# A change to a kernel

A Trainium2 kernel in raw Bass. Each change is traced through the code before it is run; then its result is given, and at the end why.

## The inputs

From the reference program:

~~~python
D_MODEL = 1024
BATCH = 1
SEQ = 256
DEPTH = 2
DEC_BATCH = 8
DEC_SEQ = 1
PAST_LEN = 2048
PAGE_SIZE = 128
N_EVEN = (DEPTH + 1) // 2
N_ODD = DEPTH // 2
GLA_HEADS = 4
GLA_DV = D_MODEL // 2 // GLA_HEADS
GLA_DK = GLA_DV // 2
GLA_KW = GLA_HEADS * GLA_DK
GLA_VW = GLA_HEADS * GLA_DV
GLA_GATE_RANK = 16
GLA_TAU = 16.0
GLA_CHUNK = 16
CONV_CH = D_MODEL // 2
CONV_WIDTH = 31
IN0_SIZES = (GLA_KW, GLA_KW, GLA_VW, GLA_VW, GLA_GATE_RANK, 2 * CONV_CH)
IN0_WIDTH = sum(IN0_SIZES)
MIX0_WIDTH = GLA_VW + CONV_CH
POOL_WINDOWS = (2, 4, 8, 16)
POOL_GROUPS = len(POOL_WINDOWS)
POOL_GC = D_MODEL // POOL_GROUPS
POOL_BUF = max(POOL_WINDOWS) - 1
MOE_GROUPS = 4
MOE_EXPERTS = 4
MOE_TOPK = 2
MOE_FF = 512
ALPHA = (2 * DEPTH) ** 0.25
BETA = (8 * DEPTH) ** -0.25
LN_EPS = 1e-5
kernel_name = "hybrid_gla_conformer_pool_hmoe_step"
~~~

The reference program's inputs, by name, type and shape:

~~~text
x_prompt: float32 [1, 256, 1024]
x_sample: float32 [8, 1, 1024]
state_gla: float32 [1, 8, 4, 64, 128]
state_conv: float32 [1, 8, 30, 512]
state_pool: float32 [1, 8, 15, 1024]
c_prompt: float32 [1, 1024]
c_sample: float32 [8, 1024]
w_ada: float32 [2, 2, 1024, 3072]
b_ada: float32 [2, 2, 3072]
ln_g: float32 [2, 2, 1024]
ln_b: float32 [2, 2, 1024]
w_in_even: float32 [1, 1024, 2576]
w_a2: float32 [1, 16, 256]
b_a: float32 [1, 256]
gla_norm_g: float32 [1, 512]
conv_w: float32 [1, 31, 512]
conv_b: float32 [1, 512]
conv_ln_g: float32 [1, 512]
conv_ln_b: float32 [1, 512]
w_out_even: float32 [1, 1024, 1024]
w_grp_pool: float32 [1, 4, 256, 256]
pool_scale: float32 [1, 1024]
w_out_odd: float32 [1, 1024, 1024]
w_coarse: float32 [2, 1024, 4]
b_coarse: float32 [2, 4]
w_fine: float32 [2, 4, 1024, 4]
b_fine: float32 [2, 4, 4]
w_gate: float32 [2, 4, 4, 1024, 512]
w_up: float32 [2, 4, 4, 1024, 512]
w_down: float32 [2, 4, 4, 512, 1024]
~~~

## The kernel

This version passes the check below. Parts that the changes do not touch are left out, as marked.

~~~python
from contextlib import ExitStack
import numpy as np
import concourse.bass as bass
from concourse import mybir
F32 = mybir.dt.float32
I32 = mybir.dt.int32
ALU = mybir.AluOpType
ACT = mybir.ActivationFunctionType
AX_X = mybir.AxisListType.X
P = 128
D = 1024
KD = D // P
SEQ = 256
NS = 8
T = SEQ + NS
TT = 3
# ... lines 17 to 21 left out
WINDOWS = (2, 4, 8, 16)
EXPERTS = 16
FF = 512
# ... lines 25 to 30 stand in the diff
TAU = 16.0
LEVELS = 7
NONE = 8192.0
FAR = 1e30
ADA_UNITS = 6
V_LNG, V_LNB, V_BA, V_GN, V_CB, V_CLG, V_CLB, V_PS, V_CW = 96, 128, 160, 162, 166, 170, 174, 178, 186
V_ALL = V_CW + TAPS * CC
# ... lines 38 to 44 stand in the diff
K_VALID = K_SELC + 2 * NS
K_DESC = K_VALID + TT
K_ALL = K_DESC + 4
# ... lines 48 to 51 left out
RING = 6
U_OO = U_PRE + 3 * 16
MOE_BASE = [U_PRE, U_OO + 2]
def shape_constants():
    k = np.zeros((P, K_ALL), np.float32)
    i = np.arange(P)
    k[:, K_ID:K_ID + P] = np.eye(P)
    k[:, K_ONE:K_ONE + P] = 1.0
    k[:, K_TRI:K_TRI + P] = i[:, None] < i[None, :]
    k[:, K_MASK:K_MASK + P] = np.eye(P)
    for lv in range(LEVELS):
# ... lines 63 to 69 stand in the diff
        k[b, K_SELB + C * b:K_SELB + C * (b + 1)] = 1.0
        for j in range(PBUF):
            for w, win in enumerate(WINDOWS):
                k[b * PBUF + j, K_SELP + NS * w + b] = float(j >= PBUF - (win - 1))
# ... lines 74 to 77 left out
    k[:, K_DESC:K_DESC + 4] = np.arange(4, 0, -1)
    return k
class Steps:
    def __init__(self, eng, sem):
        self.eng, self.sem, self.value, self.done = eng, sem, {}, []
    def __call__(self, ins, signal=None):
        s = self.sem if signal is None else signal
        ins.then_inc(s, 1)
        self.value[s.name] = self.value.get(s.name, 0) + 1
        self.done.append((s, self.value[s.name]))
        return ins
    def sync(self, back=0):
        if len(self.done) > back:
            self.eng.wait_ge(*self.done[-1 - back])
def build(nc, I, O):
    with ExitStack() as ctx:
        def sb(name, shape, dt=F32):
            return ctx.enter_context(nc.sbuf_tensor(name, shape, dt))
        def sem(name):
            return ctx.enter_context(nc.semaphore(name))
        ring = sb("ring", [P, RING, 4096])
        con = sb("con", [P, K_ALL])
        vec = sb("vec", [P, V_ALL])
        x = sb("x", [P, KD, T])
        h = sb("h", [P, KD, T])
        t1 = sb("t1", [P, KD, T])
        t2 = sb("t2", [P, KD, T])
        acc = sb("acc", [P, KD, T])
        htm = sb("htm", [P, TT, D])
        stat = sb("stat", [P, T])
        ada = sb("ada", [P, 4, 24, 9])
# ... lines 109 to 122 stand in the diff
        v_ = part(4 * T).rearrange("p (a t) -> p a t", t=T)
        g_ = part(4 * T).rearrange("p (a t) -> p a t", t=T)
# ... lines 125 to 129 left out
        hf, t1f, t2f, af = (b[:, :, :].rearrange("p k t -> p (k t)") for b in (h, t1, t2, acc))
        dE = t1f[:, 0:4 * SEQ]
        qt = hf[:, 0:4 * SEQ].rearrange("p (a t) -> p a t", a=2)
        kt = hf[:, 4 * SEQ:8 * SEQ].rearrange("p (a t) -> p a t", a=2)
        att = t2f[:, 0:HEADS * 3 * P].rearrange("p (h b t) -> p h b t", h=HEADS, b=3)
        kltm = t2f[:, HEADS * (SEQ + P):HEADS * (SEQ + 2 * P)].rearrange("p (a n) -> p a n", a=4)
        vtm = af[:, 0:2 * FF].rearrange("p (a n) -> p a n", a=2)
        vstm = af[:, 2 * FF:3 * FF]
        cs = af[:, 0:2 * D].rearrange("p (a n) -> p a n", a=2)
        conv_prod = part(2 * FF).rearrange("p (a n) -> p a n", a=2)
        wrep = part(FF)
# ... lines 141 to 150 stand in the diff
        pb = part(KD * PW).rearrange("p (k t) -> p k t", k=KD)
        wgrp = part(4 * 2 * SEQ).rearrange("p (g c n) -> p g c n", g=4, c=2)
# ... lines 153 to 194 stand in the diff
        s_mix1 = sem("mixer1_small_in")
        unit_in = [sem(f"slot_filled{i}") for i in range(RING)]
        s_out = sem("stored")
        act_n, dve_n, pool_n = sem("act_steps"), sem("dve_steps"), sem("pool_steps")
        ev = {}
        def E(name):
            if name not in ev:
                ev[name] = sem(name)
# ... lines 203 to 213 left out
        def unit_ready(pe, u):
            pe.wait_ge(unit_in[u % RING], 16 * (u // RING + 1))
        def slot(u, m):
            return ring[:, u % RING, :].rearrange("p (k n) -> p k n", k=m)
        def bcast(ap, shape):
            return ap.broadcast_to(shape)
# ... lines 220 to 224 left out
        for s in (0, ):
            stream += [ksplit(I["w_ada"][s // 2, s % 2][:, FF * n:FF * (n + 1)]) for n in range(ADA_UNITS)]
        stream += [ksplit(w_in[:, a:a + FF]) for a in (0, zcols["ug"], zcols["ua"], zcols["v"], zcols["g"])]
        for s in (1, 2):
            stream += [ksplit(I["w_ada"][s // 2, s % 2][:, FF * n:FF * (n + 1)]) for n in range(ADA_UNITS)]
# ... lines 230 to 240 stand in the diff
                                 (V_CLG, 1, 74, "conv_ln_g"), (V_CLB, 1, 78, "conv_ln_b"),
                                 (V_PS, 1, 82, "pool_scale"), (V_CW, 2, 0, "conv_w")):
# ... lines 243 to 248 left out
        Z_BY = ["d" if nm in ("la", "ua") else "a" for nm, _ in Z_TILES]
# ... lines 250 to 254 left out
        def _(sp):
            sp.dma_start(con[:, :], I["shape_constants"]).then_inc(s_con, 16)
            sp.dma_start(cs[0:1, 0, :], I["c_prompt"]).then_inc(s_c, 16)
            sp.dma_start(cs[1:9, 0, :], I["c_sample"]).then_inc(s_c, 16)
            sp.wait_ge(s_rows, 16 * N_ROWS)
            sp.wait_ge(s_x, 32)
            for u, src in enumerate(stream):
                if u >= RING:
                    unit_free(sp, u - RING)
                sp.dma_start(ring[:, u % RING, :].rearrange("p (k n) -> p k n", k=KD), src)\
                    .then_inc(unit_in[u % RING], 16)
# ... lines 266 to 271 left out
            def fill_first_two(l, free):
                for n in range(RING):
                    free[n]()
                    u = MOE_BASE[l] + n
# ... lines 276 to 289 stand in the diff
            fill_rest(0)
            chunks14 = sp.value_load(tab[0][0:1, EXPERTS - 1:EXPERTS], min_val=1, max_val=MAXCH)
# ... lines 292 to 303 stand in the diff
            fill_rest(1)
        @block.tensor
        def _(pe):
            mm, tr = nc.tensor.matmul, nc.tensor.transpose
            def ada_unit(s, n):
# ... lines 309 to 314 left out
                w = slot(u, KD)
                for m in range(4):
                    for k in range(KD):
                        c0 = 9 * (4 * n + m)
# ... lines 319 to 340 left out
            def routing(l):
                for t in range(TT):
                    n = min(P, T - t * P)
                    o = bank[6][0:n, 20 * t:20 * t + 20]
                    for k in range(KD):
                        mm(o, h[:, k, t * P:t * P + n], wr[:, l, k, :], start=(k == 0), stop=False)
                    last = mm(o, ones[0:1, 0:n], br[0:1, l, :], start=False, stop=True)
                last.then_inc(E("route_logits"), 1)
            def ranks(l):
                pe.wait_ge(E("route_mask"), l + 1)
                for t in range(TT + 1):
                    o = bank[7][:, EXPERTS * t:EXPERTS * (t + 1)]
                    n = min(t + 1, TT)
                    for i in range(n):
                        last = mm(o, tri if i == t else ones, mask[:, i, :], start=(i == 0), stop=(i == n - 1))
# ... lines 356 to 434 stand in the diff
                o = (0, 96, 186)[i]
                last = tr(bank[6][:, o:o + n], rowsA[0:n, i, :], ident[0:n, 0:n])
            last.then_inc(E("vec_tr"), 1)
            pe.wait_ge(E("silu_c"), 1)
            for k in range(KD):
                last = tr(bank[5][:, 9 * k:9 * k + 9], cs[0:9, 0, P * k:P * (k + 1)], ident[0:9, 0:9])
# ... lines 441 to 484 left out
            for s in range(LEVELS + 2):
# ... lines 486 to 491 left out
                for hd in range(HEADS):
                    o, r = bank[2 * (s % 2) + hd % 2], slice(DK * (hd % 2), DK * (hd % 2 + 1))
                    for tt in range(n):
                        tq = tt if s <= LEVELS else 1
                        c0 = P * (n * (hd // 2) + tt)
# ... lines 497 to 537 left out
            for hd in range(HEADS):
                r = slice(DK * (hd % 2), DK * (hd % 2 + 1))
                for b in range(NS):
                    c0 = NS * (hd // 2) + b
# ... lines 542 to 570 left out
            def projection(name, u, src):
                for m in range(KD):
# ... lines 573 to 580 left out
                    last.then_inc(E(name + "_done"), 1)
# ... lines 582 to 608 left out
            for m in range(KD):
                g, hf = m // 2, m % 2
# ... lines 611 to 628 left out
        def _(act):
            fn = nc.scalar.activation
            A = Steps(act, act_n)
            def copy(dst, src, signal=None, scale=1.0):
                return A(fn(dst, src, ACT.Copy, scale=scale), signal)
            for _, r, c, src in VEC_ROWS:
                act.dma_start(rowsA[r:r + src.shape[0], c, :], src).then_inc(s_rows, 16)
            act.dma_start(htm[:, 0:2, :], I["x_prompt"][0].rearrange("(t p) d -> p t d", p=P)).then_inc(s_x, 16)
            act.wait_ge(E("htm_zeroed"), 1)
            act.dma_start(htm[0:NS, 2, :], I["x_sample"][:, 0, :]).then_inc(s_x, 16)
# ... lines 639 to 714 left out
            def token_major(use, dst):
                for t in range(TT):
                    n = min(P, T - t * P)
                    act.wait_ge(E("tm_tr"), 6 * use + 2 * t + 1)
                    copy(dst[0:n, t, 0:512], bank[2 * t][0:n, :], E("tm_a"))
            def routing(l):
                act.wait_ge(E("route_logits"), l + 1)
                act.wait_ge(E("logits_zeroed"), l + 1)
                for t in range(TT):
                    n = min(P, T - t * P)
                    copy(lg[0:n, t, :], bank[6][0:n, 20 * t:20 * t + 20])
                A.sync()
                copy(cnt[:, 0:1], con[:, 0:1], E("route_lg"))
                act.wait_ge(E("route_d1"), l + 1)
                A(fn(small[1], small[0], ACT.Exp), E("route_e1"))
                act.wait_ge(E("route_d2"), l + 1)
# ... lines 731 to 751 stand in the diff
            token_major(0, htm)
            moe(0)
            layer_norm(1)
            act.wait_ge(E("pool_rows_tr"), 1)
            for i in range(2):
                copy(prow[0:PBUF + NS, 512 * i:512 * (i + 1)], bank[4 + i][0:PBUF + NS, :], E("prow_copied"))
            for m in range(KD):
                act.wait_ge(E("grp_done"), m + 1)
                A(fn(t2[:, m, :], bank[m % 4][:, 0:T], ACT.Identity, scale=vec[:, V_PS + m:V_PS + m + 1]),
# ... lines 761 to 768 left out
        def _(dve):
            v = nc.vector
            S = Steps(dve, dve_n)
            def tt(out, a, b, op, signal=None):
                return S(v.tensor_tensor(out, a, b, op), signal)
            def ts(out, a, s1, s2, op0, op1, signal=None):
                return S(v.tensor_scalar(out, a, s1, s2, op0, op1), signal)
            def stt(out, a, s, b, op0, op1, signal=None):
                return S(v.scalar_tensor_tensor(out=out, in0=a, scalar=s, in1=b, op0=op0, op1=op1), signal)
            def one_op(out, a, s1, op, signal=None):
                return S(v.tensor_scalar(out, a, s1, None, op), signal)
# ... lines 780 to 887 left out
            def level_copy(s):
                dve.wait_ge(E("level_done"), s + 1)
                S.sync()
                for r in range(2):
                    sig = E("level_copied") if r else None
# ... lines 893 to 933 left out
            flat = t1[:, 0:4, :].rearrange("p a t -> p (a t)")
# ... lines 935 to 967 left out
            def projected(name, s):
                for m in range(KD):
                    dve.wait_ge(E(name + "_done"), m + 1)
# ... lines 971 to 989 left out
            def routing(l):
# ... lines 991 to 1044 left out
                for i, b in enumerate((b1, b2)):
                    for t in range(TT):
                        tt(pick[i][:, t].rearrange("p (g e) -> p g e", g=4), grp[:, t].unsqueeze(2).broadcast_to([P, 4, 4]),
                           b[:, t].unsqueeze(1).broadcast_to([P, 4, 4]), ALU.mult)
                S.sync()
                tt(mask, pick[0], pick[1], ALU.add)
                S.sync()
                tt(mask, mask, con[:, K_VALID:K_VALID + TT].unsqueeze(2).broadcast_to([P, TT, EXPERTS]), ALU.mult,
                   E("route_mask"))
                dve.wait_ge(E("route_ranks"), l + 1)
                S(v.tensor_copy(rank, bank[7][:, 0:TT * EXPERTS].rearrange("p (t n) -> p t n", t=TT)))
                S(v.tensor_copy(cnt, bank[7][:, TT * EXPERTS:(TT + 1) * EXPERTS]), E("rank_copied"))
                S.sync()
                ts(nch, cnt, float(C), 1.0, ALU.is_gt, ALU.add)
# ... lines 1059 to 1149 stand in the diff
                    residual(2 * l + 1, f, acc[:, f, :])
                residual_samples(E("ln_r"))
# ... lines 1152 to 1154 left out
            token_major(0, htm)
# ... lines 1156 to 1194 left out
        def _(pool):
# ... lines 1196 to 1202 left out
            pool.dma_start(wa2[0:16, :], I["w_a2"][0]).then_inc(s_small, 16)
# ... lines 1204 to 1231 left out
            store(O[3][0, 0], conv_rows[0:HIST, :])
            store(O[6][0, :, HIST - 1, :], conv_rows[HIST:HIST + NS, :])
            pool.wait_ge(s_out, 16 * stores[0])
# ... lines 1235 to 1258 stand in the diff
            pool.dma_start(pbuf[0:NS * PBUF, :], I["state_pool"][0].rearrange("b j d -> (b j) d")).then_inc(s_hist, 16)
            pool.wait_ge(E("prow_copied"), 2)
            store(O[4][0, 0], prow[0:PBUF, :])
            store(O[7][0, :, PBUF - 1, :], prow[PBUF:PBUF + NS, :])
# ... lines 1263 to 1291 left out
~~~

## The check

Each version is built for the chip and then run in the instruction-level simulator with its race detector on. The run must end, and the outputs must be finite and agree with the reference within bounds. A version can fail by a data race, a semaphore race, a deadlock, NaN or inf, wrong values, a read of memory that it has not written, or a refusal by the build. The simulator fills memory that was never written with NaN and refuses most reads of bytes that still belong to an earlier tile.

## Change 1, to the kernel above

~~~diff
--- before.py
+++ after.py
@@ -25,6 +25,8 @@
 KF = FF // P
 C = 64
 WIDE = 96
+HS = 2 * T
+HGW = HS + C
 MAXCH = EXPERTS + (2 * T) // C + 1
 ALPHA = (2 * 2) ** 0.25
 EPS = 1e-5
@@ -38,7 +40,10 @@
 K_ID, K_ONE, K_TRI = 0, 128, 256
 K_MASK = 384
 K_IOTA = K_MASK + 8 * 128
-K_RCNT = K_IOTA + C
+K_SLOT = K_IOTA + HS
+K_BASE = K_SLOT + C
+K_TOK = K_BASE + MAXCH + 2
+K_RCNT = K_TOK + TT
 K_SELB = K_RCNT + 4 * SEQ
 K_SELP = K_SELB + NS * C
 K_SELC = K_SELP + 4 * NS
@@ -63,7 +68,12 @@
         b = 2 ** lv
         s, t = i[:, None] // b, i[None, :] // b
         k[:, K_MASK + P * (lv + 1):K_MASK + P * (lv + 2)] = (t == s + 1) & (s % 2 == 0)
-    k[:, K_IOTA:K_IOTA + C] = np.arange(C)
+    k[:, K_IOTA:K_IOTA + HS] = np.arange(HS)
+    k[:, K_SLOT:K_SLOT + C] = np.arange(C) - C
+    k[:, K_BASE:K_BASE + MAXCH + 2] = C * np.arange(MAXCH + 2)
+    for t in range(TT):
+        k[:, K_TOK + t] = t * P + i + 1
+    k[NS:, K_TOK + 2] = 0.0
     for w, win in enumerate(WINDOWS):
         k[:, K_RCNT + SEQ * w:K_RCNT + SEQ * (w + 1)] = 1.0 / np.minimum(win, np.arange(SEQ) + 1)
     for b in range(NS):
@@ -109,14 +119,14 @@
         cT = sb("cT", [P, KD * 9 + WIDE - 9])
         wr = sb("wr", [P, 2, KD, 20])
         br = sb("br", [1, 2, 20])
-        work = sb("work", [P, 9728])
+        work = sb("work", [P, 9152])
         used = [0]
         def part(cols, restart=None):
             if restart is not None:
                 used[0] = restart
             a = used[0]
             used[0] += cols
-            assert used[0] <= 9728, used[0]
+            assert used[0] <= 9152, used[0]
             return work[:, a:a + cols]
         q_ = part(2 * T, 0).rearrange("p (a t) -> p a t", t=T)
         k_ = part(2 * T).rearrange("p (a t) -> p a t", t=T)
@@ -141,10 +151,10 @@
         alr = stat[:, :]
         asmp = part(2 * NS).rearrange("p (a t) -> p a t", a=2)
         gfin = part(2 * DV).rearrange("p (a n) -> p a n", a=2)
-        conv_rows = part(FF)
+        conv_rows = conv_prod[:, 0, :]
         ysmp = part(CC * NS).rearrange("p (c b) -> p c b", c=CC)
-        wa2 = part(SEQ)
-        walr = part(KD * 16).rearrange("p (k n) -> p k n", k=KD)
+        wa2 = t2f[:, 1536:1536 + SEQ]
+        walr = t2f[:, 1536 + SEQ:1536 + SEQ + KD * 16].rearrange("p (k n) -> p k n", k=KD)
         state = htm[:, 0:2, :].rearrange("p a (b n) -> p (a b) n", n=2 * DV)
         PW = 16 + SEQ
         pa = part(KD * PW, 0).rearrange("p (k t) -> p k t", k=KD)
@@ -153,42 +163,55 @@
         pbuf = part(D)
         prow = part(D)
         psmp = part(KD * NS).rearrange("p (k b) -> p k b", k=KD)
-        hg = part(KD * C, 0)
-        hg_pad = part(WIDE - C)
-        sel = part(TT * C)
-        sel_pad = part(WIDE - C)
-        selw = part(TT * C).rearrange("p (t n) -> p t n", t=TT)
-        hot = [part(TT * C).rearrange("p (t n) -> p t n", t=TT) for _ in range(2)]
-        sig = part(KF * C).rearrange("p (k n) -> p k n", k=KF)
-        hid = part(KF * C)
-        hg_x = work[:, 0:KD * C + WIDE - C]
-        sel_x = work[:, KD * C + WIDE - C:(KD + TT) * C + 2 * (WIDE - C)]
-        ytm = part(D)
+        hg = part(KD * HGW, 0).rearrange("p (k n) -> p k n", k=KD)
+        hgc = part(KD * C).rearrange("p (k n) -> p k n", k=KD)
+        sig = part(2 * P).rearrange("p (j n) -> p j n", j=2)
+        hid = part(2 * P).rearrange("p (j n) -> p j n", j=2)
+        hidt = part(2 * P).rearrange("p (j n) -> p j n", j=2)
+        ysb = part(512)
         sct = part(T)
+        NCH = MAXCH + 1
+        picked = t2f[:, 0:TT * HS].rearrange("p (t n) -> p t n", t=TT)
+        hot_r = t1f[:, 0:2 * TT * P].rearrange("p (i t n) -> p i t n", i=2, t=TT)
+        hot_c = t1f[:, 768:768 + 4 * TT * NCH].rearrange("p (i t b c) -> p i t b c", i=2, t=TT, b=2)
+        past = t1f[:, 1080:1080 + 2 * TT * (NCH + 1)].rearrange("p (i t c) -> p i t c", i=2, t=TT)
+        hot_b = t1f[:, 1242:1242 + 2 * TT * NCH].rearrange("p (i t c) -> p i t c", i=2, t=TT)
+        ended = t1f[:, 1398:1398 + NCH * EXPERTS].rearrange("p (c e) -> p c e", e=EXPERTS)
         lg = part(TT * 20).rearrange("p (t n) -> p t n", t=TT)
         mask = part(TT * EXPERTS).rearrange("p (t n) -> p t n", t=TT)
-        pick = [part(TT * EXPERTS).rearrange("p (t n) -> p t n", t=TT) for _ in range(2)]
+        pick2 = part(2 * TT * EXPERTS).rearrange("p (i t n) -> p i t n", i=2, t=TT)
+        pick = [pick2[:, i] for i in range(2)]
         cnt = part(EXPERTS)
         nch = part(EXPERTS)
         incl = part(EXPERTS)
         tabf = part(EXPERTS + 1)
         rank = part(TT * EXPERTS).rearrange("p (t n) -> p t n", t=TT)
-        prod = part(TT * EXPERTS).rearrange("p (t n) -> p t n", t=TT)
-        prod2 = part(TT * EXPERTS).rearrange("p (t n) -> p t n", t=TT)
+        prods = part(2 * TT * EXPERTS).rearrange("p (i t n) -> p i t n", i=2, t=TT)
+        prod = prods[:, 0]
+        rank2 = part(TT * EXPERTS).rearrange("p (t n) -> p t n", t=TT)
+        off = part(EXPERTS)
+        cbase = part(EXPERTS)
+        waste = part(EXPERTS)
+        startf = part(NCH)
         small = [part(TT * 4).rearrange("p (t n) -> p t n", t=TT) for _ in range(12)]
         one = [part(TT).rearrange("p (t n) -> p t n", n=1) for _ in range(8)]
-        gslot = part(2 * TT)
+        gslot = part(2 * TT).rearrange("p (i t) -> p i t", i=2)
+        pslot = part(2 * TT).rearrange("p (i t) -> p i t", i=2)
+        psum_c = part(2 * TT).rearrange("p (i t) -> p i t", i=2)
         wsel = part(2 * TT)
+        tabs = part(2 * NCH)
         outb = htm
         tab = [sb(f"chunk_table{l}", [P, EXPERTS + 1], I32) for l in range(2)]
+        starts = [sb(f"chunk_starts{l}", [P, NCH], I32) for l in range(2)]
         onef = sb("onef", [P, EXPERTS])
         epsb = sb("epsb", [P, 1])
         rowsA = t2f[:, 0:3 * P].rearrange("p (a n) -> p a n", a=3)
         ident = con[:, K_ID:K_ID + P]
         ones = con[:, K_ONE:K_ONE + P]
         tri = con[:, K_TRI:K_TRI + P]
-        iota = con[:, K_IOTA:K_IOTA + C]
-        bank = [ctx.enter_context(nc.psum_tensor(f"bank{i}", [P, 512], F32)) for i in range(8)]
+        iota = con[:, K_IOTA:K_IOTA + HS]
+        banks = ctx.enter_context(nc.psum_tensor("bank", [P, 8, 512], F32))
+        bank = [banks[:, i, :] for i in range(8)]
         ADA = bank[7]
         s_con, s_rows, s_x, s_c, s_small, s_state, s_hist = map(sem, (
             "constants_in", "vectors_in", "x_in", "c_in", "small_in", "state_in", "history_in"))
@@ -230,11 +253,12 @@
         stream += [ksplit(I["w_out_even"][0][:, FF * n:FF * (n + 1)]) for n in range(2)]
         stream += [ksplit(I["w_ada"][1, 1][:, FF * n:FF * (n + 1)]) for n in range(ADA_UNITS)]
         assert len(stream) == U_PRE
-        M = [{n: sem(f"{n}{l}") for n in (
-            "table_ready", "hot_ready", "sel_ready", "hot_weighted", "selw_ready", "gather_done", "selwt_done",
-            "gateup_done", "down_done", "scatter_products", "hg_copied", "sig_done", "t_done",
-            "hid_done", "yt_copied_a", "yt_copied_d", "sct_copied", "scatter_adds", "zeroed",
-            "slots_moved")} for l in range(2)]
+        ONCE = {n: sem(n) for n in ("table_ready", "starts_ready", "picked_ready", "gathered", "hg_copied", "hots_ready",
+                                    "tabs_done", "tabs_copied", "zeroed")}
+        M = [{**ONCE, **{n: sem(f"{n}{l}") for n in (
+            "chunk_ready", "gu1_done", "gu2_done", "sig1_done", "sig2_done", "mul1_done", "mul2_done", "hid1_done",
+            "hid2_done", "ht1_done", "ht2_done", "ht1_copied", "ht2_copied", "down_done", "y_copied", "scat_ready",
+            "scattered", "added_a", "added_b")}} for l in range(2)]
         VEC_ROWS = []
         for col, t, r0, name in ((0, 0, 0, "b_ada"), (V_LNG, 1, 0, "ln_g"), (V_LNB, 1, 32, "ln_b"),
                                  (V_BA, 1, 64, "b_a"), (V_GN, 1, 66, "gla_norm_g"), (V_CB, 1, 70, "conv_b"),
@@ -276,14 +300,14 @@
                     sp.dma_start(slot(u, KD if n % 3 < 2 else KF), expert_unit(l, n % 3, n // 3))\
                         .then_inc(unit_in[u % RING], 16)
             def fill_rest(l):
-                sp.wait_ge(M[l]["table_ready"], 1)
+                sp.wait_ge(M[l]["table_ready"], l + 1)
                 with sp.Fori(1, EXPERTS // 2) as ep:
                     for j in range(2):
                         e = sp.snap(2 * ep + j)
                         chunks = sp.value_load(tab[l][0:1, bass.ds(e - 1, 1)], min_val=1, max_val=MAXCH)
                         for i in range(3):
                             u = MOE_BASE[l] + 3 * j + i
-                            sp.wait_ge(M[l]["gateup_done" if i < 2 else "down_done"], chunks)
+                            sp.wait_ge(M[l]["gu2_done" if i < 2 else "down_done"], chunks)
                             sp.dma_start(slot(u, KD if i < 2 else KF), expert_unit(l, i, bass.ds(e, 1)))\
                                 .then_inc(unit_in[u % RING], 16)
             fill_first_two(0, [lambda n=n: unit_free(sp, U_PRE + n - RING) for n in range(RING)])
@@ -292,12 +316,12 @@
             chunks15 = sp.value_load(tab[0][0:1, EXPERTS:EXPERTS + 1], min_val=1, max_val=MAXCH)
             for n in range(2):
                 u = U_OO + n
-                sp.wait_ge(M[0]["gateup_done"], chunks14)
+                sp.wait_ge(M[0]["gu2_done"], chunks14)
                 sp.dma_start(slot(u, KD), ksplit(I["w_out_odd"][0][:, FF * n:FF * (n + 1)]))\
                     .then_inc(unit_in[u % RING], 16)
             fill_first_two(1, [lambda: sp.wait_ge(M[0]["down_done"], chunks14),
-                               lambda: sp.wait_ge(M[0]["gateup_done"], chunks15),
-                               lambda: sp.wait_ge(M[0]["gateup_done"], chunks15),
+                               lambda: sp.wait_ge(M[0]["gu2_done"], chunks15),
+                               lambda: sp.wait_ge(M[0]["gu2_done"], chunks15),
                                lambda: sp.wait_ge(M[0]["down_done"], chunks15),
                                lambda: unit_free(sp, U_OO),
                                lambda: unit_free(sp, U_OO + 1)])
@@ -356,79 +380,95 @@
                 last.then_inc(E("route_ranks"), 1)
             def moe(l):
                 m = M[l]
-                G, GU, YT, ST, SC = bank[0], bank[1], (bank[3], bank[4]), bank[5], (bank[6], bank[7])
+                GU, HT, Y = bank[0:2], bank[2], bank[3]
                 def gather():
                     for f in range(KD):
-                        n = min(WIDE, 512 - C * f)
+                        if f >= 4:
+                            pe.wait_ge(m["hg_copied"], KD * l + f - 3)
                         for t in range(TT):
-                            last = mm(G[:, C * f:C * f + n], htm[:, t, P * f:P * (f + 1)], sel_x[:, C * t:C * t + n],
-                                      start=(t == 0), stop=(t == TT - 1))
-                    last.then_inc(m["gather_done"], 1)
-                def scatter_ready(g1):
-                    pe.wait_ge(m["yt_copied_a"], g1)
-                    pe.wait_ge(m["yt_copied_d"], g1)
-                    pe.wait_ge(m["sct_copied"], g1)
-                def scatter(f, adds):
-                    pe.wait_ge(m["scatter_adds"], adds[f])
-                    mm(SC[f % 2][:, 0:T], ytm[0:C, P * f:P * (f + 1)], sct[0:C, :],
-                       start=True, stop=True).then_inc(m["scatter_products"], 1)
-                def adds_before(g):
-                    return [pe.snap((g + 1) * KD + max(f - 1, 0)) for f in range(KD)]
+                            if f == 0:
+                                pe.wait_ge(m["picked_ready"], TT * l + t + 1)
+                            for i in range(2):
+                                last = mm(bank[2 * (f % 4) + i][:, 0:T], htm[:, t, P * f:P * (f + 1)],
+                                          picked[:, t, T * i:T * (i + 1)], start=(t == 0), stop=(t == TT - 1))
+                        last.then_inc(m["gathered"], 1)
+                def tables():
+                    pe.wait_ge(m["hots_ready"], l + 1)
+                    pe.wait_ge(m["hg_copied"], KD * l + 6)
+                    for n in range(2 * TT):
+                        i, t = divmod(n, TT)
+                        last = mm(bank[3][:, 0:2 * NCH], hot_r[:, i, t, :], hot_c[:, i, t].rearrange("p b c -> p (b c)"),
+                                  start=(n == 0), stop=(n == 2 * TT - 1))
+                    last.then_inc(m["tabs_done"], 1)
+                def gate_up(j, s, signal):
+                    for k in range(KD):
+                        for hf in range(2):
+                            r = slice(C * hf, C * (hf + 1))
+                            c0 = FF * k + 2 * P * hf + P * j
+                            last = mm(GU[j][r, 0:2 * P].rearrange("p (a n) -> p a n", a=2), hgc[:, k, :],
+                                      ring[:, s:s + 2, c0:c0 + P], start=(k == 0), stop=(k == KD - 1))
+                    last.then_inc(signal, 1)
+                def down(j, wd):
+                    for hf in range(2):
+                        for dh in range(2):
+                            last = mm(Y[C * dh:C * (dh + 1), :], hidt[:, j, C * hf:C * (hf + 1)],
+                                      wd[:, 2 * hf + j, 512 * dh:512 * (dh + 1)],
+                                      start=(j == 0 and hf == 0), stop=(j == 1 and hf == 1))
+                    return last
+                def scatter(q, added, value):
+                    pe.wait_ge(added, value)
+                    for dh in range(2):
+                        r = slice(C * dh, C * (dh + 1))
+                        last = mm(bank[4 + 2 * (q % 2) + dh][:, 0:T], ysb[r, P * q:P * (q + 1)], sct[r, :],
+                                  start=True, stop=True)
+                    last.then_inc(m["scattered"], 1)
                 pe.wait_ge(E("tm_a"), TT * (l + 1))
                 pe.wait_ge(E("tm_d"), TT * (l + 1))
-                pe.sem_inc(m["gather_done"], 1)
-                pe.sem_inc(m["selwt_done"], 1)
-                pe.wait_ge(m["zeroed"], 1)
-                pe.wait_ge(m["table_ready"], 1)
-                pe.wait_ge(m["sel_ready"], 1)
                 gather()
+                tables()
+                pe.sem_inc(m["y_copied"], 1)
+                pe.sem_inc(m["scat_ready"], 1)
+                pe.sem_inc(m["added_a"], 1)
+                pe.sem_inc(m["added_b"], 1)
+                pe.wait_ge(m["zeroed"], l + 1)
+                pe.wait_ge(m["table_ready"], l + 1)
                 with pe.Fori(0, EXPERTS // 2) as ep:
                     for j in range(2):
                         u = MOE_BASE[l] + 3 * j
                         lo = pe.value_load(tab[l][0:1, bass.ds(2 * ep + j, 1)], min_val=0, max_val=MAXCH)
                         hi = pe.value_load(tab[l][0:1, bass.ds(2 * ep + j + 1, 1)], min_val=1, max_val=MAXCH)
                         filled = [pe.snap((ep + ((u + i) // RING + 1)) * 16) for i in range(3)]
-                        wg, wu, wd = slot(u, KD), slot(u + 1, KD), slot(u + 2, KF)
+                        s, wd = u % RING, slot(u + 2, KF)
                         with pe.Fori(lo, hi) as g:
                             g1 = pe.snap(g + 1)
-                            g2 = pe.snap(g + 2)
-                            adds = adds_before(g)
-                            pe.wait_ge(m["hg_copied"], g1)
-                            pe.wait_ge(m["hid_done"], g1)
-                            for i, w in enumerate((wg, wu)):
+                            a1, a2 = pe.snap(2 * g + 1), pe.snap(2 * g + 2)
+                            pe.wait_ge(m["chunk_ready"], g1)
+                            for i in range(2):
                                 pe.wait_ge(unit_in[(u + i) % RING], filled[i])
-                                for f in range(KF):
-                                    c0 = C * (KF * i + f)
-                                    n = min(WIDE, 512 - c0)
-                                    for k in range(KD):
-                                        last = mm(GU[:, c0:c0 + n], w[:, k, P * f:P * (f + 1)],
-                                                  hg_x[:, C * k:C * k + n],
-                                                  start=(k == 0), stop=(k == KD - 1))
-                            last.then_inc(m["gateup_done"], 1)
-                            pe.wait_ge(m["sel_ready"], g2)
-                            gather()
-                            pe.wait_ge(m["selw_ready"], g1)
-                            scatter_ready(g1)
-                            for f in range(KD):
-                                scatter(f, adds)
-                                if f == 0:
-                                    pe.wait_ge(m["hid_done"], g2)
-                                    pe.wait_ge(unit_in[(u + 2) % RING], filled[2])
-                                half, k = divmod(f, KF)
-                                last = mm(YT[half][0:C, :], hid[:, C * k:C * (k + 1)],
-                                          wd[:, k, 512 * half:512 * (half + 1)], start=(k == 0), stop=(k == KF - 1))
-                            last.then_inc(m["down_done"], 1)
-                            for t in range(TT):
-                                n = min(P, T - t * P)
-                                last = tr(ST[0:C, t * P:t * P + n], selw[0:n, t, :], ident[0:n, 0:n])
-                            last.then_inc(m["selwt_done"], 1)
+                            gate_up(0, s, m["gu1_done"])
+                            gate_up(1, s, m["gu2_done"])
+                            pe.wait_ge(m["hid1_done"], g1)
+                            tr(HT[:, 0:P], hid[:, 0, :], ident).then_inc(m["ht1_done"], 1)
+                            pe.wait_ge(m["y_copied"], g1)
+                            pe.wait_ge(m["scat_ready"], g1)
+                            scatter(0, m["added_a"], a1)
+                            scatter(1, m["added_b"], a1)
+                            pe.wait_ge(m["hid2_done"], g1)
+                            pe.wait_ge(m["ht1_copied"], g1)
+                            tr(HT[:, P:2 * P], hid[:, 1, :], ident).then_inc(m["ht2_done"], 1)
+                            pe.wait_ge(unit_in[(u + 2) % RING], filled[2])
+                            down(0, wd)
+                            pe.wait_ge(m["ht2_copied"], g1)
+                            down(1, wd).then_inc(m["down_done"], 1)
+                            scatter(2, m["added_a"], a2)
+                            scatter(3, m["added_b"], a2)
                 total = pe.value_load(tab[l][0:1, EXPERTS:EXPERTS + 1], min_val=EXPERTS, max_val=MAXCH)
-                end = pe.snap(total + 1)
-                adds = adds_before(total)
-                pe.wait_ge(m["hg_copied"], end)
-                scatter_ready(end)
-                for f in range(KD):
-                    scatter(f, adds)
+                g1 = pe.snap(total + 1)
+                a1, a2 = pe.snap(2 * total + 1), pe.snap(2 * total + 2)
+                pe.wait_ge(m["y_copied"], g1)
+                pe.wait_ge(m["scat_ready"], g1)
+                for q in range(4):
+                    scatter(q, m["added_" + "ab"[q % 2]], (a1, a2)[q // 2])
             pe.wait_ge(s_con, 16)
             pe.wait_ge(s_rows, 16 * N_ROWS)
             for i, n in enumerate((96, 90, 124)):
@@ -731,21 +771,27 @@
                 A(fn(small[6], small[5], ACT.Exp), E("route_e2"))
             def moe(l):
                 m = M[l]
-                G, GU, YT = bank[0], bank[1], bank[3]
-                flat = lambda ap: ap.rearrange("p k n -> p (k n)")
-                act.wait_ge(m["table_ready"], 1)
+                GU, HT, Y = bank[0:2], bank[2], bank[3]
+                for f in range(KD):
+                    act.wait_ge(m["gathered"], KD * l + f + 1)
+                    b = 2 * (f % 4)
+                    copy(hg[:, f, 0:HS].rearrange("p (i n) -> p i n", i=2), banks[:, b:b + 2, 0:T], m["hg_copied"])
+                act.wait_ge(m["table_ready"], l + 1)
                 total = act.value_load(tab[l][0:1, EXPERTS:EXPERTS + 1], min_val=EXPERTS, max_val=MAXCH)
-                act.sem_inc(m["yt_copied_a"], 1)
-                act.wait_ge(m["gather_done"], 2)
-                fn(hg, G[:, :], ACT.Copy).then_inc(m["hg_copied"], 1)
                 with act.Fori(0, total) as g:
-                    g1, g3 = act.snap(g + 1), act.snap(g + 3)
-                    act.wait_ge(m["gateup_done"], g1)
-                    fn(flat(sig), GU[:, 0:KF * C], ACT.Sigmoid).then_inc(m["sig_done"], 1)
-                    act.wait_ge(m["gather_done"], g3)
-                    fn(hg, G[:, :], ACT.Copy).then_inc(m["hg_copied"], 1)
+                    g1 = act.snap(g + 1)
+                    g4 = act.snap(4 * g + 4)
+                    act.wait_ge(m["gu1_done"], g1)
+                    fn(sig[:, 0, :], GU[0][:, 0:P], ACT.Sigmoid).then_inc(m["sig1_done"], 1)
+                    act.wait_ge(m["gu2_done"], g1)
+                    fn(sig[:, 1, :], GU[1][:, 0:P], ACT.Sigmoid).then_inc(m["sig2_done"], 1)
+                    act.wait_ge(m["ht1_done"], g1)
+                    fn(hidt[:, 0, :], HT[:, 0:P], ACT.Copy).then_inc(m["ht1_copied"], 1)
+                    act.wait_ge(m["ht2_done"], g1)
+                    fn(hidt[:, 1, :], HT[:, P:2 * P], ACT.Copy).then_inc(m["ht2_copied"], 1)
                     act.wait_ge(m["down_done"], g1)
-                    fn(ytm[0:C, 0:512], YT[0:C, :], ACT.Copy).then_inc(m["yt_copied_a"], 1)
+                    act.wait_ge(m["scattered"], g4)
+                    fn(ysb, Y, ACT.Copy).then_inc(m["y_copied"], 1)
             layer_norm(0)
             act.wait_ge(E("mix0_stored"), 1)
             routing(0)
@@ -1059,91 +1105,111 @@
                 for j in range(2, (T + C - 1) // C):
                     S.sync()
                     stt(nch, cnt, float(C * j), nch, ALU.is_gt, ALU.add)
+                S(v.tensor_tensor_scan(off, onef[:, :], cnt, 0.0, ALU.mult, ALU.add))
                 S.sync()
                 S(v.tensor_tensor_scan(incl, onef[:, :], nch, 0.0, ALU.mult, ALU.add))
-                S.sync()
+                tt(off, off, cnt, ALU.subtract)
+                S.sync()
+                tt(rank2, rank, off.unsqueeze(1).broadcast_to([P, TT, EXPERTS]), ALU.add)
+                S.sync()
+                tt(prods, pick2, rank2.unsqueeze(1).broadcast_to([P, 2, TT, EXPERTS]), ALU.mult)
+                S.sync()
+                S(v.tensor_reduce(gslot, prods, AX_X, ALU.add))
+                S.sync()
+                for t in range(TT):
+                    one_op(picked[:, t, :], iota, gslot[:, 0, t:t + 1], ALU.is_equal)
+                for t in range(TT):
+                    S.sync(TT - 1)
+                    stt(picked[:, t, :], iota, gslot[:, 1, t:t + 1], picked[:, t, :], ALU.is_equal, ALU.add,
+                        M[l]["picked_ready"])
                 S(v.memset(tabf[:, 0:1], 0.0))
                 S(v.tensor_copy(tabf[:, 1:EXPERTS + 1], incl))
                 S.sync()
                 S(v.tensor_copy(tab[l][:, :], tabf), M[l]["table_ready"])
-                tt(cnt, incl, nch, ALU.subtract)
-                S.sync()
-                one_op(cnt, cnt, float(C), ALU.mult)
-                S.sync()
-                tt(rank, rank, cnt.unsqueeze(1).broadcast_to([P, TT, EXPERTS]), ALU.add)
-                S.sync()
-                gs = gslot.rearrange("p (i t) -> p i t", i=2)
+                stt(waste, nch, float(C), cnt, ALU.mult, ALU.subtract)
+                tt(ended[0:1], iota[0:1, 0:NCH].unsqueeze(2).broadcast_to([1, NCH, EXPERTS]),
+                   incl[0:1].unsqueeze(1).broadcast_to([1, NCH, EXPERTS]), ALU.is_ge)
+                S.sync()
+                tt(ended[0:1], ended[0:1], waste[0:1].unsqueeze(1).broadcast_to([1, NCH, EXPERTS]), ALU.mult)
+                S.sync()
+                S(v.tensor_reduce(startf[0:1].unsqueeze(2), ended[0:1], AX_X, ALU.add))
+                S.sync()
+                tt(startf[0:1], con[0:1, K_BASE:K_BASE + NCH], startf[0:1], ALU.subtract)
+                S.sync()
+                S(v.tensor_copy(starts[l][0:1, :], startf[0:1]), M[l]["starts_ready"])
+                tt(cbase, incl, nch, ALU.subtract)
+                S.sync()
+                one_op(cbase, cbase, float(C), ALU.mult)
+                S.sync()
+                tt(rank2, rank, cbase.unsqueeze(1).broadcast_to([P, TT, EXPERTS]), ALU.add)
+                S.sync()
+                tt(prods, pick2, rank2.unsqueeze(1).broadcast_to([P, 2, TT, EXPERTS]), ALU.mult)
+                S.sync()
+                S(v.tensor_reduce(pslot, prods, AX_X, ALU.add))
+                S.sync()
+                tt(past, pslot.unsqueeze(3).broadcast_to([P, 2, TT, NCH + 1]),
+                   con[:, K_BASE:K_BASE + NCH + 1].unsqueeze(1).unsqueeze(1).broadcast_to([P, 2, TT, NCH + 1]), ALU.is_ge)
+                S.sync()
+                S(v.tensor_reduce(psum_c, past, AX_X, ALU.add))
+                tt(hot_b, past[:, :, :, 0:NCH], past[:, :, :, 1:NCH + 1], ALU.subtract)
+                S.sync()
+                stt(pslot, psum_c, -float(C), pslot, ALU.mult, ALU.add)
                 for i in range(2):
-                    tt((prod, prod2)[i], rank, pick[i], ALU.mult)
-                S.sync()
-                for i in range(2):
-                    S(v.tensor_reduce(gs[:, i, :], (prod, prod2)[i], AX_X, ALU.add))
-                S.sync()
+                    tt(hot_c[:, i, :, 0, :], hot_b[:, i], con[:, K_TOK:K_TOK + TT].unsqueeze(2).broadcast_to([P, TT, NCH]),
+                       ALU.mult)
+                    tt(hot_c[:, i, :, 1, :], hot_b[:, i], wsel[:, TT * i:TT * (i + 1)].unsqueeze(2).broadcast_to([P, TT, NCH]),
+                       ALU.mult)
+                S.sync()
+                r = iter(range(2 * TT))
+                for n in r:
+                    i, t = divmod(n, TT)
+                    one_op(hot_r[:, i, t].rearrange("p (b c) -> p b c", b=2),
+                           con[:, K_SLOT:K_SLOT + C].unsqueeze(1).broadcast_to([P, 2, C]), pslot[:, i, t:t + 1], ALU.is_equal,
+                           M[l]["hots_ready"] if n == 2 * TT - 1 else None)
             def moe(l):
                 m = M[l]
-                GU, YT, ST, SC = bank[1], bank[4], bank[5], (bank[6], bank[7])
-                flat = lambda ap: ap.rearrange("p k n -> p (k n)")
-                gs = gslot.rearrange("p (i t) -> p i t", i=2)
-                def hot_rows():
-                    for i in range(2):
-                        last = v.tensor_tensor(hot[i], iota.unsqueeze(1).broadcast_to([P, TT, C]),
-                                               gs[:, i, :].unsqueeze(2).broadcast_to([P, TT, C]), ALU.is_equal)
-                    last.then_inc(m["hot_ready"], 1)
-                def move_slots():
-                    v.tensor_scalar(gslot, gslot, -float(C), None, ALU.add).then_inc(m["slots_moved"], 1)
-                def add(f):
-                    return v.tensor_tensor(acc[:, f, :], acc[:, f, :], SC[f % 2][:, 0:T], ALU.add)\
-                        .then_inc(m["scatter_adds"], 1)
+                GU = bank[0:2]
                 for f in range(KD):
-                    v.memset(acc[:, f, :], 0.0).then_inc(m["scatter_adds"], 1)
-                dve.sem_inc(m["hid_done"], 1)
-                v.memset(sct, 0.0).then_inc(m["sct_copied"], 1)
-                v.memset(ytm[:, 512:1024], 0.0).then_inc(m["yt_copied_d"], 1)
-                v.memset(hg_pad, 0.0)
-                v.memset(sel_pad, 0.0)
-                S(v.memset(ytm[:, 0:512], 0.0), m["zeroed"])
-                hot_rows()
-                dve.wait_ge(m["hot_ready"], 1)
-                move_slots()
-                dve.wait_ge(m["selw_ready"], 1)
-                dve.wait_ge(m["slots_moved"], 1)
-                hot_rows()
-                dve.wait_ge(m["hot_ready"], 2)
-                move_slots()
+                    S(v.memset(acc[:, f, :], 0.0))
+                S(v.memset(hg[:, :, HS:HGW], 0.0))
+                S(v.memset(ysb, 0.0))
+                S(v.memset(sct, 0.0), m["zeroed"])
+                dve.wait_ge(m["tabs_done"], l + 1)
+                S(v.tensor_copy(tabs, bank[3][:, 0:2 * NCH]), m["tabs_copied"])
+                dve.wait_ge(m["tabs_copied"], l + 1)
+                dve.wait_ge(m["zeroed"], l + 1)
+                def product(j, g1, g):
+                    sig_done, mul_done, hid_done = (m[f"{n}{j + 1}_done"] for n in ("sig", "mul", "hid"))
+                    dve.wait_ge(sig_done, g1)
+                    v.tensor_tensor(sig[:, j, :], sig[:, j, :], GU[j][:, 0:P], ALU.mult).then_inc(mul_done, 1)
+                    dve.wait_ge(mul_done, g1)
+                    v.scalar_tensor_tensor(out=hid[:, j, :], in0=sig[:, j, :], scalar=tabs[:, bass.ds(NCH + g, 1)],
+                                           in1=GU[j][:, P:2 * P], op0=ALU.mult, op1=ALU.mult).then_inc(hid_done, 1)
+                def add(q, g4):
+                    dve.wait_ge(m["scattered"], g4)
+                    v.tensor_tensor(acc[:, q:KD:4, :], acc[:, q:KD:4, :], banks[:, 4 + 2 * (q % 2):6 + 2 * (q % 2), 0:T],
+                                    ALU.add).then_inc(m["added_" + "ab"[q % 2]], 1)
                 total = dve.value_load(tab[l][0:1, EXPERTS:EXPERTS + 1], min_val=EXPERTS, max_val=MAXCH)
-                S.sync()
                 with dve.Fori(0, total) as g:
-                    g1, g2, g3 = dve.snap(g + 1), dve.snap(g + 2), dve.snap(g + 3)
-                    g8 = [dve.snap(g * KD + f) for f in range(KD + 1)]
-                    added = dve.snap((g + 1) * KD)
-                    dve.wait_ge(m["sig_done"], g1)
-                    v.tensor_tensor(flat(sig), flat(sig), GU[:, 0:KF * C], ALU.mult).then_inc(m["t_done"], 1)
-                    dve.wait_ge(m["t_done"], g1)
-                    v.tensor_tensor(hid, flat(sig), GU[:, KF * C:2 * KF * C], ALU.mult)\
-                        .then_inc(m["hid_done"], 1)
-                    dve.wait_ge(m["scatter_adds"], added)
-                    for f in range(KD):
-                        dve.wait_ge(m["scatter_products"], g8[f + 1])
-                        add(f)
-                    dve.wait_ge(m["down_done"], g1)
-                    v.tensor_copy(ytm[0:C, 512:1024], YT[0:C, :]).then_inc(m["yt_copied_d"], 1)
-                    dve.wait_ge(m["selwt_done"], g2)
-                    v.tensor_copy(sct[0:C, :], ST[0:C, 0:T]).then_inc(m["sct_copied"], 1)
-                    dve.wait_ge(m["selw_ready"], g2)
-                    dve.wait_ge(m["slots_moved"], g2)
-                    hot_rows()
-                    dve.wait_ge(m["hot_ready"], g3)
-                    move_slots()
-                t8 = [dve.snap(total * KD + f) for f in range(KD + 1)]
-                end = dve.snap(total + 1)
-                dve.wait_ge(m["selw_ready"], end)
-                dve.wait_ge(m["hg_copied"], end)
-                added = dve.snap((total + 1) * KD)
-                dve.wait_ge(m["scatter_adds"], added)
-                for f in range(KD):
-                    dve.wait_ge(m["scatter_products"], t8[f + 1])
-                    add(f)
-                dve.wait_ge(m["scatter_adds"], dve.snap((total + 2) * KD))
+                    g1 = dve.snap(g + 1)
+                    a1 = dve.snap(2 * g + 1)
+                    g4 = [dve.snap(4 * g + q + 1) for q in range(4)]
+                    for j in range(2):
+                        product(j, g1, g)
+                    dve.wait_ge(m["added_a"], a1)
+                    dve.wait_ge(m["added_b"], a1)
+                    for q in range(4):
+                        add(q, g4[q])
+                    v.tensor_scalar(sct, iota[:, 1:T + 1], tabs[:, bass.ds(g, 1)], None, ALU.is_equal)\
+                        .then_inc(m["scat_ready"], 1)
+                a1 = dve.snap(2 * total + 1)
+                dve.wait_ge(m["added_a"], a1)
+                dve.wait_ge(m["added_b"], a1)
+                for q in range(4):
+                    add(q, dve.snap(4 * total + q + 1))
+                end = dve.snap(2 * total + 3)
+                dve.wait_ge(m["added_a"], end)
+                dve.wait_ge(m["added_b"], end)
             def moe_and_residual(l):
                 moe(l)
                 for f in range(KD):
@@ -1235,24 +1301,17 @@
             pool.nop().then_inc(E("mix0_stored"), 1)
             def moe(l):
                 m = M[l]
-                flat = lambda ap: ap.rearrange("p k n -> p (k n)")
-                w = wsel.rearrange("p (i t) -> p i t", i=2)
-                pool.wait_ge(m["table_ready"], 1)
+                pool.wait_ge(m["starts_ready"], l + 1)
+                pool.wait_ge(m["table_ready"], l + 1)
                 total = pool.value_load(tab[l][0:1, EXPERTS:EXPERTS + 1], min_val=EXPERTS, max_val=MAXCH)
-                end = pool.snap(total + 1)
-                with pool.Fori(0, end) as g:
-                    g1 = pool.snap(g + 1)
-                    w1, w2 = pool.snap(g * 2 + 1), pool.snap(g * 2 + 2)
-                    pool.wait_ge(m["hot_ready"], g1)
-                    pool.wait_ge(m["gather_done"], g1)
-                    v.tensor_tensor(sel, flat(hot[0]), flat(hot[1]), ALU.add).then_inc(m["sel_ready"], 1)
-                    pool.wait_ge(m["sel_ready"], g1)
-                    for i in range(2):
-                        v.tensor_tensor(hot[i], hot[i], w[:, i, :].unsqueeze(2).broadcast_to([P, TT, C]), ALU.mult)\
-                            .then_inc(m["hot_weighted"], 1)
-                    pool.wait_ge(m["hot_weighted"], w2)
-                    pool.wait_ge(m["selwt_done"], g1)
-                    v.tensor_tensor(flat(selw), flat(hot[0]), flat(hot[1]), ALU.add).then_inc(m["selw_ready"], 1)
+                first = pool.value_load(starts[l][0:1, 0:1], min_val=0, max_val=HS)
+                pool.wait_ge(m["zeroed"], l + 1)
+                pool.wait_ge(m["hg_copied"], KD * (l + 1))
+                v.tensor_copy(hgc, hg[:, :, bass.ds(first, C)]).then_inc(m["chunk_ready"], 1)
+                with pool.Fori(1, total) as g:
+                    a = pool.value_load(starts[l][0:1, bass.ds(g, 1)], min_val=0, max_val=HS)
+                    pool.wait_ge(m["gu2_done"], pool.snap(g))
+                    v.tensor_copy(hgc, hg[:, :, bass.ds(a, C)]).then_inc(m["chunk_ready"], 1)
             moe(0)
             pool.wait_ge(E("ln_r"), 2)
             pool.dma_start(wgrp, I["w_grp_pool"][0].rearrange("g (c p) n -> p g c n", p=P)).then_inc(s_hist, 16)
~~~

### Trace

1. The diff, hunk by hunk.
 - Constants: HS = 2*264 = 528, HGW = 592. K_IOTA grows to 528 columns; K_SLOT, K_BASE and K_TOK are new.
 - `work` shrinks from 9728 to 9152. `conv_rows` moves onto `conv_prod[:, 0, :]`, and `wa2` and `walr` move into t2f.
 - MoE parts are rebuilt: hg, hgc, sig, hid, hidt, ysb, sct, plus picked in t2f and hot_r, hot_c, past, hot_b, ended in t1f. `banks` becomes one PSUM tensor.
 - Semaphores: ONCE is shared by both layers; the others are per layer.
 - SP waits change from gateup_done to gu2_done, and table_ready takes l+1.
 - PE, ACT, DVE and Pool moe bodies, and the tail of routing, are rewritten.

2. Sizes. MAXCH = 16 + 528//64 + 1 = 25, NCH = 26. K_BASE holds MAXCH+2 = 27 columns, and `past` reads NCH+1 = 27. In t1f (8*264 = 2112 columns):
 - hot_r takes 0..768.
 - hot_c takes 4*3*26 = 312, ending at 1080.
 - past takes 2*3*27 = 162, ending at 1242.
 - hot_b takes 156, ending at 1398.
 - ended takes 26*16 = 416, ending at 1814.

 All are disjoint. picked takes 3*528 = 1584 of t2f's 2112. The moved wa2 takes 1536..1792 and walr 1792..1920, which fits.

3. `work` total. hg 8*592 = 4736, hgc 512, sig, hid and hidt 768, ysb 512, sct 264: 6792. lg 60, mask 48, pick2 96, cnt, nch and incl 48, tabf 17, rank 48, prods 96, rank2 48, off, cbase and waste 48, startf 26: 535, giving 7327. small 144, one 24, gslot, pslot and psum_c 18, wsel 6, tabs 52: 244, giving 7571. This is below 9152. The pool-phase parts are pa 8*272 = 2176, pb 2176, wgrp 2048, pbuf 1024, prow 1024, psmp 64 and possibly unseen ones: 8512. The first-phase sum includes left-out parts, so it cannot be formed. Constants grow by 464+64+27+3 = 558 columns against 576 freed in work.

4. Does `walr`/`wa2` in t2f collide? att takes 4*3*128 = 1536 columns, 0..1536. kltm is `t2f[:, HEADS*(SEQ+P):...]` = 1536..2048, overlapping wa2 and walr. rowsA is 0..384. kltm is written when the chunk keys are transposed, after the decay gates were computed from wa2; those lines are left out. The gate projection feeds the decays, and those feed kltm, so data dependence orders them. t2 is also layer-norm scratch, and the load of walr on Pool sits in left-out lines. The printed lines show no other write of t2's columns 1536 to 1920 ahead of the gates, so this stays open on unseen code.

5. `conv_rows` on `conv_prod[:, 0, :]`. Stores read it at `store(O[3][0, 0], conv_rows[0:HIST, :])`, then Pool waits `s_out`. conv_prod's use for the sample convolution is left out. Whether the row copy waits for those products cannot be read from the printed lines.

6. Gather. For f, banks 2*(f%4)+i receive htm times picked, 264 fp32 = 1056 bytes, within a bank. Waits: f=4 needs hg_copied ≥ 8l+1, f=7 needs 8l+4. ACT raises one increment per f, so four groups of two banks rotate correctly. For layer 1, ONCE counts reach 8 after layer 0, and 8*1+f-3 is right. First use of banks 6 and 7 at f=3: the routing reads of bank 6 (lg) and bank 7 (rank, cnt) must be done. picked_ready needs gslot, which came through rank, and picked_ready t=0 comes after S.sync. The cnt copy precedes on the same DVE chain. Bank 6 was read by ACT before route_lg, which DVE consumed. Banks 0..5 held token-major transposes, and the waits on tm_a and tm_d close them.

7. htm pad rows. Token tile 2 has 8 rows; rows 8..127 of htm[:,2] are multiplied by picked. `htm_zeroed` and the old gather used the same full K = 128, and mask K_VALID does not reach pick. For a pad row, pick is not masked. gslot for a pad row is rank+off at the picked expert. Does it pick a slot and add? htm's pad is zero, if finite, so the contribution is 0. In tables, K_TOK is zero on pad rows (`k[NS:, K_TOK+2] = 0`), but the weight column has `hot_b*wsel` with no mask. A pad row could add wsel into a slot's weight. Which slot? rank for pads is the count of valid picks of the expert before it: tri over mask gives, for pads at tile 2, the full count. pslot = 64*cbase + cnt, the slot just after the expert's last real token, or the next chunk start when cnt is a multiple of 64.

8. Follow that last case. With cnt a multiple of 64, say 64, nch = 1 and pslot = 64*(cbase+1), which is slot 0 of the next expert's first chunk. The pad's wsel would be added there. Pad logits: `logits_zeroed` leaves lg = 0 for pads, so all experts tie, and K_DESC breaks the tie to fixed experts 0 and 1 of group 0 or similar. The old code added the pad's weight in hot too, but its transpose read `selw[0:n]` with n = 8, dropping pads. The new tables matmul sums all 128 partitions of hot_r and hot_c. Harm therefore needs the count of expert 0 or 1 to be exactly 64 or 128, or 0: with cnt 0, nch = 1 and pslot stays inside its own empty chunk, with K_TOK sum 0. An exact multiple is improbable on fixed data. Otherwise slot cnt has token 0, and sct compares `iota[1:265]` with 0: no match.

9. Empty slots of a chunk: hgc holds the next expert's rows, finite, with token 0 and no sct column. In picked, a pad's gslot adds zero rows. For gslot = 528 = HS, no iota matches, so that is harmless. Columns 528..592 of hg are zeroed.

10. Starts. start = 64c − sum of waste over experts ended by c. For c = 25, beyond total, waste sums to 64*total−528, so the start is at least 528 but unused. Used starts are ≤ 528, and `bass.ds(a, 64)` ends at ≤ 592. `iota[0:1,0:NCH] ≥ incl` is correct.

11. hot_r. K_SLOT = n−64; pslot becomes pslot − 64*psum_c, where psum_c = floor+1, so it gives r−64 in both halves. The matmul output is partitions 0..127, both halves duplicated. tabs: columns 0..25 token, 26..51 weight, `NCH+g` right. bank[3] waits hg_copied ≥ 8l+6: f=5 used banks 2 and 3, and f=5 is the sixth copy. That closes bank 3.

12. Gate-up. Output partitions r = hf*64; moving operand ring[:, s:s+2, c0:c0+P], where c0 = 512k+256hf+128j. u%RING must be 0 or 3: U_PRE and U_OO+2 must be multiples of 3 apart from wrap. The slots in fill_rest and the unit order were unchanged, and `filled` uses (u+i)//RING constant in ep. If s were 5, s:s+2 would exceed the ring. U_OO+2−U_PRE = 50, so if U_PRE%6 = 0, layer 1 starts at 2: s = 2 and 5. ring[:, 5:7] is then out of range. U_PRE must be resolved from the stream: ada 6, w_in 5, ada 12, w_out 2, ada 6 = 31.

13. U_PRE = 31 gives s = 1 and 4. U_OO is 79, so layer 1 starts at 81 and s = 3 and 0. Both pairs are contiguous inside the six slots.

14. Loop trips:
 - At g=0, scatter(0) waits added_a ≥ 1 (the PE's own increment) on zero ysb and sct. DVE's q=0 raises it to 2, and scatter(2) waits for 2.
 - At g=5, the scatters wait 11 and 12.
 - The final wait is 1 + 2(total+1) = 2total+3, which matches `end`.
 - ysb is overwritten only after scattered ≥ 4g+4. sct is rewritten after the fourth add.
 - Bank 2 is guarded by ht1_copied and ht2_copied, and bank 3 by y_copied. Banks 0 and 1 are guarded by hid1_done and hid2_done of the previous trip. hgc is guarded by gu2_done ≥ g.
 - The PE seeds of y_copied and scat_ready precede every other increment through gu and scattered, so no wait mixes orders.

15. Feature mapping: q and dh give f = q+4dh, and `acc[:, q:KD:4, :]` pairs with banks 4+2(q%2)+dh. GU halves lie in different quadrants, so their start flags are independent. The Trainium skill's PSUM page puts the cleared bits per bank and quadrant.

16. Weighing. The riskiest new access in printed code is the hg slice at a table-driven start, closed by the start bound of 528 and the zeroed tail. The open risks are wa2 and walr inside t2, whose neighbours are left out, conv_rows on conv_prod, and the pad weight in an exact-64 case. None is shown to fail, so the forecast is a pass, with a wrong value or race as the alternative.

Verdict before the run: it passes the check (chance of passing: 72 in 100).

### Result

The version failed with a data race.

~~~text
RaceCondition: Single-core race (core 0)
WRITE(work) without proper synchronization with prior op READ(work) that updates stored to 144, but this WRITE only waited on stored >= 128. The prior op is SDMA packets on SWDGE queue 0 (qPoolDynamic) engines 0,1,2,3,4,5,6,7,8,9,10,11,12,13,14 (#34 on engine 0).
Prior Instruction I-4247 :  PL DMACopy wait:S[prow_copied]>=2 out=[dt.float32@out_4_set:[[1024, 15], [1, 1024]]] in=[dt.float32@work_set+7424:[[9152, 15], [1, 1024]]] queue=qPoolDynamic mode=Copy oob_is_err=True cce_op=AluOpType.bypass single_packet=False ant_dge_precooked=False  update:S[stored]+=16
Current Instruction I-3848 : DVE TensorReduce wait:S[route_lg]>=2 out=[dt.float32@work_set+7471:[[9152, 128], [1, 3]]] in=[dt.float32@work_set+6792:[[9152, 128], [20, 3], [1, 4]]] op=AluOpType.max axis=AxisListType.X  update:S[dve_steps]++1
~~~

## Trying a fix

The message names Pool's `store(O[4][0, 0], prow[0:PBUF, :])`, which reads `work` from column 7424 and raises `stored` to 144, and a DVE reduce of layer 1's routing that writes column 7471 after `stored` 128 only. `prow` spans 7424 to 8448. In the rebuilt MoE layout `lg` starts at 6792, `small` ends at 7471 and `one` begins there; `tabs` ends at 7571. Before the change the same scratch started at 3144, under `pa` and `pb`. `hg = part(KD * HGW, 0)` and its successors pushed it onto `prow`, and `prow_copied` orders the ACT copy, not the stores' reads. The O[7] store of `prow` has the same exposure. A repair must separate the columns or wait for both stores. `work` has room above 7571, so moving `prow` leaves the schedule alone and covers every overlapping scratch tile.

~~~diff
--- before.py
+++ after.py
@@ -162,5 +162,5 @@
         wgrp = part(4 * 2 * SEQ).rearrange("p (g c n) -> p g c n", g=4, c=2)
         pbuf = part(D)
-        prow = part(D)
+        prow = part(D, 7584)
         psmp = part(KD * NS).rearrange("p (k b) -> p k b", k=KD)
         hg = part(KD * HGW, 0).rearrange("p (k n) -> p k n", k=KD)
~~~

`prow` now spans 7584 to 8608 and `psmp` ends at 8672, inside 9152 and above `tabs`, so neither store meets MoE scratch. The new columns may hold tiles of the first phase, but the stores before `mix0_stored` are drained and ACT waits for that. `pbuf` still lies under `sct` to `small`; a left-out store from it could race. Layer 1's MoE and the unmasked pad weight remain untested, so a hidden second fault is the main risk. Chance of passing: 76 in 100.

The patched version passed the check.

The run confirms that giving `prow` its own columns cures the race without adding a wait or dropping an overlap or any part of the change; the patched version was not run on a chip. The try's "`pbuf` still lies under `sct` to `small`" omits the end of `ysb`, columns 6400 to 6528. The race feared there rested on left-out lines, and the check found none. Whether first-phase tiles reach the new columns of `prow` rests on left-out lines too. The try also puts the old scratch under `pa` and `pb`; columns 3144 to 3737 lay under `pb` alone. The pass does not settle the pad weight at other expert counts.

## Why change 1 failed

The deciding rule comes from the Trainium skill's DMA page: only the full completion increment shows that a DMA has finished. An order behind the copy that fills `prow` does not put a write after the stores, which Pool issues only once that copy is done, and so not after the end of their reads.

Before the change the MoE parts ended at 3737, below `wgrp`, so routing never touched `prow`; the layout was the protection.

A chip has no other ordering here, so `out_4` could be corrupted. How often is not run.

The trace in hindsight. Step 3 went wrong. It listed the pool-phase sum "8512" and the MoE end "7571", then only compared totals with 9152. It never laid the two groups over each other, although both restart at column 0. Subtracting `psmp` (64) and `prow` (1024) from 8512 gives the start of `prow`, which is below 7571. `small[8]` begins one column before that start, so the columns from there to the end of `tabs` are shared. The next question was who still reads `prow` when `routing(1)` writes there. The printed reader is the pair of stores, and no printed DVE line waits on `s_out` for them.

Step 16 named `conv_rows`, `wa2` and `walr` as open risks and left this overlap out.

Two smaller steps were also false, without bearing on the failure. Step 12 said that `u%RING` must be 0 or 3; `ring[:, s:s+2]` only rules out 5, and step 13 rightly accepts 1 and 4. Step 8 limited the harmful nonzero counts to 64 and 128, but with 264 tokens 192 and 256 are possible too.

Step 8's pad-weight case, for an expert count that is an exact nonzero multiple of 64, is untouched by the repair, so the patched version still has it; no run shows it doing harm.

To carry over. When scratch regions that share one buffer are resized, compute the column range of each phase's parts and intersect them. For every new overlap, find what orders the next phase's writes after the last access to the old tile; where that access is a DMA and the next write is an engine's, an order behind the DMA's issue alone is not enough, and a wait for its full completion is.
